# A change to a kernel

A Trainium2 kernel in Tile. Each change is traced through the code before it is run; then its result is given, and at the end why.

## The inputs

From the reference program:

~~~python
D_MODEL = 1024
BATCH = 1
SEQ = 1024
DEPTH = 1
CTX_LEN = 256
GRID_W = 64
EPS = 1e-6
HG_HEADS = 4
HG_DK = 128
HG_DV = 128
HG_KEY_WIDTH = HG_HEADS * HG_DK
HG_WIDTH = HG_HEADS * HG_DV
HG_CHUNK = 16
CM_CHUNK = 128
CM_GROUPS = 4
CM_WIDTH = 512
CM_GROUP_DIM = CM_WIDTH // CM_GROUPS
ROWS_PER_CHUNK = CM_CHUNK // GRID_W
SPLIT_IDX = (HG_KEY_WIDTH, 2 * HG_KEY_WIDTH, 3 * HG_KEY_WIDTH, 3 * HG_KEY_WIDTH + HG_WIDTH,
             3 * HG_KEY_WIDTH + 2 * HG_WIDTH, 3 * HG_KEY_WIDTH + 2 * HG_WIDTH + 2 * CM_WIDTH)
D_IN = 3 * HG_KEY_WIDTH + 2 * HG_WIDTH + 2 * CM_WIDTH + 2 * D_MODEL
N_EXPERTS = 64
TOP_K = 8
N_EXPERT_GROUPS = 8
TOPK_GROUPS = 4
D_EXPERT = 256
D_SHARED = 256
ROUTED_SCALE = 2.5
MOE_BLOCK = 256
kernel_name = 'hybrid_hgrn2_chunkmlp_moe_prefix_dit'
_drawn_inputs = setup_inputs
def setup_inputs(seed: int = 0) -> dict:
    key = jax.random.key(seed)
    ks = jax.random.split(key, 26)
    def nrm(k, shape, scale):
        return jax.random.normal(k, shape, jnp.float32) * scale
    def gain(k, shape):
        return 1.0 + nrm(k, shape, 0.05)
    D = D_MODEL
    return {
        'x': nrm(ks[0], (BATCH, SEQ, D), 1.0),
        'c': nrm(ks[1], (BATCH, D), 1.0),
        'ctx': nrm(ks[2], (BATCH, CTX_LEN, D), 1.0),
        'c_ctx': nrm(ks[3], (D,), 1.0),
        'w_ada': nrm(ks[4], (DEPTH, D, 6 * D), 0.5 * D ** -0.5),
        'b_ada': nrm(ks[5], (DEPTH, 6 * D), 0.02),
        'g_pre_mix': gain(ks[6], (DEPTH, D)),
        'g_post_mix': gain(ks[7], (DEPTH, D)),
        'g_pre_ffn': gain(ks[8], (DEPTH, D)),
        'g_post_ffn': gain(ks[9], (DEPTH, D)),
        'w_in': nrm(ks[10], (DEPTH, D, D_IN), D ** -0.5),
        'lb_logits': nrm(ks[11], (2, DEPTH + 1, HG_KEY_WIDTH), 0.1),
        'g_hgrn_out': gain(ks[12], (DEPTH, HG_DV)),
        'cm_ln_g': gain(ks[13], (DEPTH, CM_WIDTH)),
        'cm_ln_b': nrm(ks[14], (DEPTH, CM_WIDTH), 0.02),
        'w_spatial': nrm(ks[15], (DEPTH, CM_GROUPS, CM_CHUNK, CM_CHUNK), CM_CHUNK ** -0.5),
        'b_spatial': 1.0 + nrm(ks[16], (DEPTH, CM_CHUNK, CM_GROUPS), 0.1),
        'w_branch_a': nrm(ks[17], (DEPTH, HG_WIDTH, D), HG_WIDTH ** -0.5),
        'w_branch_b': nrm(ks[18], (DEPTH, CM_WIDTH, D), CM_WIDTH ** -0.5),
        'w_out': nrm(ks[19], (DEPTH, D, D), D ** -0.5),
        'w_router': nrm(ks[20], (DEPTH, D, N_EXPERTS), D ** -0.5),
        'b_router': nrm(ks[21], (DEPTH, N_EXPERTS), 0.01),
        'w_expert_gu': nrm(ks[22], (DEPTH, N_EXPERTS, D, 2 * D_EXPERT), D ** -0.5),
        'w_expert_down': nrm(ks[23], (DEPTH, N_EXPERTS, D_EXPERT, D), D_EXPERT ** -0.5),
        'w_shared_gu': nrm(ks[24], (DEPTH, D, 2 * D_SHARED), D ** -0.5),
        'w_shared_down': nrm(ks[25], (DEPTH, D_SHARED, D), D_SHARED ** -0.5),
    }
def setup_inputs(seed=0):
    import zlib
    import numpy as np
    out = dict(_drawn_inputs(seed))
    spreads = {}
    factors = {'ctx': 8.0, 'c_ctx': 8.0, 'g_post_ffn': 3.779, 'lb_logits': 6.965, 'cm_ln_b': 4.69}
    for name, (base, spread) in spreads.items():
        noise = np.random.default_rng([zlib.crc32(name.encode()), seed]).standard_normal(out[name].shape)
        drawn = base * np.exp(spread * noise) if base else spread * noise
        out[name] = jnp.asarray(drawn.astype(out[name].dtype))
    for name, factor in factors.items():
        out[name] = (out[name] * factor).astype(out[name].dtype)
    return out
~~~

## The kernel

This version passes the check below. Parts that the changes do not touch are left out, as marked.

~~~python
from contextlib import ExitStack
import concourse.bass as bass
import concourse.tile as tile
from concourse import mybir
from concourse.bass import ds
from concourse.masks import make_identity
from concourse._compat import with_exitstack
F32 = mybir.dt.float32
F32R = mybir.dt.float32r
F16 = mybir.dt.float16
BF16 = mybir.dt.bfloat16
I32 = mybir.dt.int32
AF = mybir.ActivationFunctionType
OP = mybir.AluOpType
AX = mybir.AxisListType
PSUM = bass.MemoryType.PSUM
DRAM = bass.MemoryType.DRAM
P = 128
D = 1024
T = 1024
L = 256
NH = 4
KB = D // P
# ... lines 24 to 27 left out
C_Q, C_FF, C_FB, C_I, C_G, C_U, C_V, C_GA, C_GB = 0, 512, 1024, 1536, 2048, 2560, 3072, 3584, 4608
@with_exitstack
def layer(ctx: ExitStack, tc, x, c, cx, c_ctx, w_ada, b_ada, g_pre_mix, g_post_mix, g_pre_ffn, g_post_ffn, w_in,
          lb_logits, g_hgrn_out, cm_ln_g, cm_ln_b, w_spatial, b_spatial, w_branch_a, w_branch_b,
          w_out, w_router, b_router, w_expert_gu, w_expert_down, w_shared_gu, w_shared_down, out, dbg=None):
    nc = tc.nc
    V, A, G, TE, SP = nc.vector, nc.scalar, nc.gpsimd, nc.tensor, nc.sync
    x, cx = x[0], cx[0]
    w_ada, w_in, w_out = w_ada[0], w_in[0], w_out[0]
    wba, wbb = w_branch_a[0], w_branch_b[0]
    def dump(name, ap, idx=None):
        if dbg and name in dbg:
            d = dbg[name]
            SP.dma_start(d if idx is None else d[idx], ap)
    cp = ctx.enter_context(tc.tile_pool(name="const", bufs=1))
    ph1 = ExitStack()
    c1 = ph1.enter_context(tc.tile_pool(name="const1", bufs=1))
    ident = cp.tile([P, P], F32, name="ident")
    make_identity(nc, ident)
# ... lines 47 to 61 left out
    with tc.tile_pool(name="setup", bufs=1) as sp_:
# ... lines 63 to 71 left out
        V.tensor_scalar(c16i, colI, 4, None, op0=OP.arith_shift_right)
# ... lines 73 to 75 left out
        V.tensor_tensor(ge, ge, c16, op=OP.mult)
# ... lines 77 to 80 left out
    vt = c1.tile([P, 64], F32, name="vt")
    scl = c1.tile([P, KB, 2], F32, name="scl")
    A1 = c1.tile([P, KB, 2], F32, name="A1")
    B1 = c1.tile([P, KB, 2], F32, name="B1")
    lbp = c1.tile([P, 8], F32, name="lbp")
    lbm = c1.tile([P, 8], F32, name="lbm")
    gout = c1.tile([P, 1], F32, name="gout")
    def rsqrt(pool, ss, n, mul, nm):
        v = pool.tile([P, n], F32, name=f"rv{nm}", tag="rv", bufs=3)
        i = pool.tile([P, n], I32, name=f"ri{nm}", tag="ri", bufs=3)
        y = pool.tile([P, n], F32, name=f"ry{nm}", tag="ry", bufs=4)
        t = pool.tile([P, n], F32, name=f"rt{nm}", tag="rt", bufs=3)
        V.tensor_scalar(v, ss, mul, EPS, op0=OP.mult, op1=OP.add)
        V.tensor_scalar(i, v.bitcast(I32), 1, None, op0=OP.arith_shift_right)
        V.tensor_scalar(y.bitcast(I32), i, -1.0, float(0x5F3759DF), op0=OP.mult, op1=OP.add)
        for _ in range(3):
            V.tensor_tensor(t, y, y, op=OP.mult)
            V.scalar_tensor_tensor(t, t, -0.5, v, op0=OP.mult, op1=OP.mult)
            V.scalar_tensor_tensor(y, t, 1.5, y, op0=OP.add, op1=OP.mult)
        return y
    def split(h, l, src, heng="act"):
        if heng == "act":
            A.copy(h, src)
        else:
            V.tensor_copy(h, src)
        V.tensor_sub(l, src, h.bitcast(F32))
    def mm3(ps, terms):
        n = len(terms)
        for i, (ah, al, bh, bl) in enumerate(terms):
            TE.matmul(ps, ah, bh, start=(i == 0), stop=False)
            TE.matmul(ps, ah, bl, start=False, stop=False)
# ... lines 112 to 136 stand in the diff
    sg_ = t2("sg_", (P, 16))
    A.activation(sg_, vt[:, 0:16], AF.Sigmoid)
    V.tensor_tensor(scl.rearrange("p k s -> p s k"), vt[:, 0:16].rearrange("p (s k) -> p s k", s=2),
                    sg_.rearrange("p (s k) -> p s k", s=2), op=OP.mult)
    lbv = vt[:, 40:56].rearrange("p (a b k) -> p a b k", a=2, b=2)
    lm = t2("lm", (P, 8))
    lmv = lm.rearrange("p (a k) -> p a k", a=2)
    V.tensor_tensor(lmv, lbv[:, :, 0, :], lbv[:, :, 1, :], op=OP.max)
    le = t2("le", (P, 2, 8))
    for b in range(2):
        V.tensor_tensor(le[:, b].rearrange("p (a k) -> p a k", a=2), lbv[:, :, b, :], lmv, op=OP.subtract)
    A.activation(le, le, AF.Exp)
    V.tensor_tensor(lm, le[:, 0], le[:, 1], op=OP.add)
# ... lines 150 to 169 stand in the diff
            xs = []
            for hf in range(2):
                xq = t2(f"x{sn}{i}{hf}")
                SP.dma_start(xq, src[r0 + i * P:r0 + (i + 1) * P, hf * 512:(hf + 1) * 512])
                xs.append(xq)
            sq = t2(f"sq{sn}{i}")
            s2 = t2(f"s2{sn}{i}", (P, 2))
            for hf in range(2):
                A.activation(sq, xs[hf], AF.Square, accum_out=s2[:, hf:hf + 1])
            V.tensor_tensor(ss[:, i:i + 1], s2[:, 0:1], s2[:, 1:2], op=OP.add)
            xt.append(xs)
        rs = rsqrt(pp, ss[:, 0:nt], nt, 1.0 / D, f"x{sn}")
# ... lines 182 to 187 stand in the diff
        else:
            hs2 = [t2(f"hh{sn}{k}", (P, 2, 256), F32R) for k in range(KB // 2)]
            ls2 = [t2(f"hl{sn}{k}", (P, 2, 256), F32R) for k in range(KB // 2)]
            hs = [hs2[k // 2][:, k % 2] for k in range(KB)]
            ls = [ls2[k // 2][:, k % 2] for k in range(KB)]
        for k in range(KB):
            pt = ptr(f"pt{sn}{k}")
            for i in range(nt):
                TE.transpose(pt[:, i * P:(i + 1) * P], xt[i][k // 4][:, (k % 4) * P:(k % 4 + 1) * P], ident)
            f = t2(f"f{sn}{k}")
            A.activation(f[:, 0:n], pt[:, 0:n], AF.Identity, bias=B1[:, k, s:s + 1], scale=A1[:, k, s:s + 1])
            V.tensor_copy(hs[k], f[:, 0:n])
            V.tensor_sub(ls[k], f[:, 0:n], hs[k].bitcast(F32))
# ... lines 201 to 206 stand in the diff
            raw = pp.tile([P, 2, 512], F32, name=f"wr{nm}{kp}", tag="wr", bufs=3)
            SP.dma_start(raw, w_in[kp * 256:(kp + 1) * 256, col:col + 512].rearrange("(k p) f -> p k f", p=P))
            for j in range(2):
                h, l = t2(f"w{nm}h{kp}{j}", dt=F32R), t2(f"w{nm}l{kp}{j}", dt=F32R)
                split(h, l, raw[:, j])
                r.append((h, l))
        return r
    def narrow(w, col, nm, nk=KB):
        raw = pp.tile([P, nk, P], F32, name=f"wr{nm}", tag="wr", bufs=3)
        SP.dma_start(raw, w[:, col:col + P].rearrange("(k p) f -> p k f", p=P))
        h = pp.tile([P, nk, P], F32R, name=f"wh{nm}", tag="wh", bufs=2)
        l = pp.tile([P, nk, P], F32R, name=f"wl{nm}", tag="wl", bufs=2)
        split(h, l, raw)
        return h, l
    def tokrows(w, si, i, nm):
        ps = pmm(f"ps{nm}")
        mm3(ps, [(hh[si][k][:, i * P:(i + 1) * P], hl[si][k][:, i * P:(i + 1) * P], w[k][0], w[k][1])
                 for k in range(KB)])
        return ps
    def featrows(hw, si, nm):
        n = 512 if si < 2 else 256
        ps = pmm(f"ps{nm}")
        mm3(ps[:, 0:n], [(hw[0][:, k], hw[1][:, k], hh[si][k], hl[si][k]) for k in range(KB)])
# ... lines 230 to 244 stand in the diff
            n = 512 if si < 2 else 256
            ps = featrows(hw, si, f"{nm}{h}{si}")
            s = pj(f"s{nm}{h}{si}", n)
            A.activation(s, ps, AF.Sigmoid)
            if nm[0] == "f":
                m = pj(f"m{nm}{h}{si}", n)
                A.activation(m, ps, AF.Sigmoid, scale=-1.0)
                r[nm, si] = (s, m)
            else:
                V.tensor_tensor(s, s, ps, op=OP.mult)
                r[nm, si] = s
    def proj(h):
        r = {}
        for nm, col in (("q", C_Q), ("f0", C_FF), ("f1", C_FB), ("g", C_G)):
            project(nm, col, h, (0, 1), r)
        return r
    def bc16(ap):
        return ap
    def gates(h, d, si, pr):
        n = 512 if si < 2 else 256
        nsb, nch = n // P, n // 16
        sp, sm = pr[f"f{d}", si]
        ix = d * 4 + h
        lbP, lbM = lbp[:, ix:ix + 1], lbm[:, ix:ix + 1]
        nm = f"{h}{d}{si}"
        A.activation(sp, sp, AF.Ln, bias=lbP, scale=lbM)
        cc = t2(f"cc{nm}", (P, n))
# ... lines 272 to 279 left out
        X = pp.tile([P, 4 * nch + nsb], F32, name=f"X{nm}", tag="X", bufs=8)
        In = pp.tile([P, nch], F32, name=f"In{nm}", tag="In", bufs=2)
# ... lines 282 to 290 left out
        V.tensor_tensor(b8(FK), tot.unsqueeze(2).broadcast_to((P, nsb, 8)), In8, op=OP.subtract)
# ... lines 292 to 294 left out
        if need:
            V.tensor_tensor(FQ, In, Tl, op=OP.subtract)
            p3 = In8[:, :, 3 if d == 0 else 4].unsqueeze(2).broadcast_to((P, nsb, 4))
            kh = slice(0, 4) if d == 0 else slice(4, 8)
            qh = slice(4, 8) if d == 0 else slice(0, 4)
# ... lines 300 to 305 left out
            A.activation(X, X, AF.Exp)
        else:
            A.activation(X[:, nch:2 * nch], FK, AF.Exp)
            A.activation(Xt, Xt, AF.Exp)
        bc = lambda a: a.unsqueeze(2).broadcast_to((P, nch, 16))
        e = t2(f"el{nm}", (P, n))
        V.tensor_tensor(ch(e), bc(Tl), c3, op=OP.subtract)
        A.activation(e, e, AF.Exp)
        V.scalar_tensor_tensor(e, sm, lbM, e, op0=OP.mult, op1=OP.mult)
        ke = e
        kI = t2(f"kI{nm}", (P, n))
        V.tensor_tensor(ch(kI), ch(ke), bc(FK), op=OP.mult)
        r = dict(kI=kI, tot=Xt)
        if need:
            q = pr["q", si]
# ... lines 321 to 323 left out
            A.activation(kd, dm, AF.Exp, scale=-1.0)
            A.activation(dm, dm, AF.Exp)
            A.activation(cc, cc, AF.Exp)
            V.scalar_tensor_tensor(kd, sm, lbM, kd, op0=OP.mult, op1=OP.mult)
# ... lines 328 to 344 left out
    def kTrans(h, d, si, g):
        nsb = 4 if si < 2 else 2
        pt = ptr(f"pk{h}{d}{si}")
        for s in range(nsb):
            TE.transpose(pt[:, s * P:(s + 1) * P], g["kI"][:, s * P:(s + 1) * P], ident)
        kt = t2(f"kt{h}{d}{si}", (P, nsb * P))
        A.copy(kt, pt[:, 0:nsb * P])
        return kt
    def scores(h, si, gf, gb):
        at = phg(f"at{h}{si}")
        dp = phg(f"dp{h}{si}", (P, 2, 4, 32))
# ... lines 356 to 376 left out
        A.copy(at_s, at)
# ... lines 378 to 382 left out
        A.copy(dg[:, 1], dp[:, 1])
        av = at_s.rearrange("p (s b j) -> p s b j", s=4, b=4)
        m = lambda t: t.rearrange("p (b j) -> p b j", b=4).unsqueeze(1).broadcast_to((P, 4, 4, 32))
        dv = lambda i: dg[:, i].unsqueeze(2).broadcast_to((P, 4, 4, 32))
        V.copy_predicated(av, m(triF), dv(0))
        V.copy_predicated(av, m(lowS), dv(1))
        return at_s
    dr = ctx.enter_context(tc.tile_pool(name="dram", bufs=1, space=DRAM))
    asp = dr.tile([512, T], F32, name="asp")
    marks = {}
    def hgrn(h, pr):
        g, kt = {}, {}
        hs = slice(h * P, (h + 1) * P)
        ats = []
        for si in range(2):
            for d in range(2):
                g[d, si] = gates(h, d, si, pr)
                kt[d, si] = kTrans(h, d, si, g[d, si])
            ats.append(scores(h, si, g[0, si], g[1, si]))
        S = {}
        for d in range(2):
            for si in range(2):
                S[d, si] = t2(f"S{h}{d}{si}")
            lat = [(i // 4, i % 4) for i in range(8)]
            if d == 1:
                lat = lat[::-1]
            si, b = lat[0]
# ... lines 410 to 416 stand in the diff
                prev = o
        for si in range(2):
            po = phg(f"po{h}{si}")
            for b in range(4):
                bs = slice(b * P, (b + 1) * P)
                TE.matmul(po[:, bs], ats[si][:, bs], v_lat[si * 4 + b][:, hs], start=True, stop=False)
                TE.matmul(po[:, bs], g[0, si]["qI"][:, bs], S[0, si][:, bs], start=False, stop=False)
                TE.matmul(po[:, bs], g[1, si]["qI"][:, bs], S[1, si][:, bs], start=False, stop=True)
            on = t2(f"on{h}{si}")
            ss = pp.tile([P, 4], F32, name=f"hss{h}{si}", tag="hss", bufs=2)
            for b in range(4):
                bs = slice(b * P, (b + 1) * P)
                A.activation(on[:, bs], po[:, bs], AF.Square, accum_out=ss[:, b:b + 1])
            rs = rsqrt(pp, ss, 4, 1.0 / P, f"h{h}{si}")
            for b in range(4):
                bs = slice(b * P, (b + 1) * P)
                V.tensor_scalar(on[:, bs], po[:, bs], rs[:, b:b + 1], None, op0=OP.mult)
            pt = ptr(f"pa{h}{si}")
            for b in range(4):
                bs = slice(b * P, (b + 1) * P)
                TE.transpose(pt[:, bs], on[:, bs], ident)
            a = on
            V.scalar_tensor_tensor(a, pt, gout, pr["g", si], op0=OP.mult, op1=OP.mult)
            dump("aT", a, (hs, slice(si * 512, si * 512 + 512)))
            marks['asp'] = SP.dma_start(asp[hs, si * 512:si * 512 + 512], a)
    s_ctx = {}
    def context():
        for h in range(NH):
            for d in range(2):
                r = {}
                project(f"f{d}", (C_FF, C_FB)[d], h, (2,), r)
                g = gates(h, d, 2, r)
                kt = kTrans(h, d, 2, g)
# ... lines 450 to 456 stand in the diff
                    else:
                        V.scalar_tensor_tensor(st, prev, g["tot"][:, b:b + 1], pu, op0=OP.mult, op1=OP.add)
                    prev = st
                s_ctx[h, d] = st
                dump("sctx", st, d * 4 + h)
    bT = {}
    def spatial():
        wst = t2("wst", (P, 4, P))
        bzp = phg("bzp", (P, 4, P))
        bbc = t2("bbc")
        SP.dma_start(bbc, cm_ln_b[0:1, :].broadcast_to((P, 512)))
        bsc = pp.tile([P, 4], F32, name="bsc", tag="bsc")
        SP.dma_start(bsc, b_spatial[0])
        wsp = t2("wsp", (P, 4, P))
        SP.dma_start(wsp, w_spatial[0].rearrange("g p q -> p g q"))
        pw = ptr("pw", (P, 4, P))
        for g in range(4):
            TE.transpose(pw[:, g], wsp[:, g], ident)
        A.copy(wst, pw)
        for g in range(4):
            dg = t2(f"bsd{g}", (P, P))
            V.tensor_scalar(dg, ident, bsc[:, g:g + 1], None, op0=OP.mult)
            TE.matmul(bzp[:, g], bbc[:, g * P:(g + 1) * P], wst[:, g], start=True, stop=False)
            TE.matmul(bzp[:, g], ones, dg, start=False, stop=True)
        bz = t2("bz", (P, 4, P))
        A.copy(bz, bzp)
        wv = wide(C_V, "cv")
        vn = []
        for si in range(2):
            for i in range(4):
                ps = tokrows(wv, si, i, f"cv{si}{i}")
                va = t2(f"va{si}{i}")
                A.activation(va, ps, AF.Gelu_apprx_tanh)
                st = pp.tile([P, 6], F32, name=f"bst{si}{i}", tag="bst", bufs=2)
                ag = pp.tile([P, 2], F32, name=f"bag{si}{i}", tag="bag", bufs=2)
                V.bn_stats(st, va)
                V.bn_aggr(ag, st)
                rs = rsqrt(pp, ag[:, 1:2], 1, 1.0, f"l{si}{i}")
                V.tensor_scalar(va, va, ag[:, 0:1], rs, op0=OP.subtract, op1=OP.mult)
                vn.append(va)
        for g in range(4):
            hw = narrow(w_in, C_U + g * P, f"u{g}")
            for si in range(2):
                pz = phg(f"pz{g}{si}")
                for i in range(4):
                    TE.matmul(pz[:, i * P:(i + 1) * P], vn[si * 4 + i][:, g * P:(g + 1) * P], wst[:, g], start=True, stop=True)
                z = t2(f"z{g}{si}")
                V.scalar_tensor_tensor(z.rearrange("p (n q) -> p n q", n=4), pz.rearrange("p (n q) -> p n q", n=4),
                                       vt[:, 56 + g:57 + g], bz[:, g].unsqueeze(1).broadcast_to((P, 4, P)),
                                       op0=OP.mult, op1=OP.add)
                ps = featrows(hw, si, f"u{g}{si}")
                u = t2(f"u{g}{si}")
                A.activation(u, ps, AF.Gelu_apprx_tanh)
                V.tensor_tensor(z, z, u, op=OP.mult)
                bh, bl = t2(f"bh{g}{si}", dt=F32R), t2(f"bl{g}{si}", dt=F32R)
                split(bh, bl, z)
                dump("bT", z, (slice(g * P, (g + 1) * P), slice(si * 512, si * 512 + 512)))
                bT[g, si] = (bh, bl)
    ysp = dr.tile([D, T], F32, name="ysp")
    def branch_b():
        for j in range(KB):
            wg = narrow(w_in, C_GB + j * P, f"gb{j}")
            wb = narrow(wbb, j * P, f"bb{j}", 4)
            for si in range(2):
                ps = featrows(wg, si, f"gb{j}{si}")
                s = t2(f"sgb{j}{si}")
                A.activation(s, ps, AF.Sigmoid)
# ... lines 524 to 557 stand in the diff
                split(yh, yl, s)
                yT[j, si] = (yh, yl)
    arow = dr.tile([4, D], F32, name="arow")
    def ada_rows():
        for m in range(8):
            co = 2048 + m * 512
            acc = t2(f"ac{m}")
            for kp in range(4):
                raw = pp.tile([P, 2, 512], F32, name=f"wr_ad{m}{kp}", tag="wr", bufs=3)
                SP.dma_start(raw, w_ada[kp * 256:(kp + 1) * 256, co:co + 512].rearrange("(k p) f -> p k f", p=P))
                for j in range(2):
                    sk = scl[:, kp * 2 + j, 0:1]
                    if kp + j == 0:
                        V.tensor_scalar(acc, raw[:, j], sk, None, op0=OP.mult)
                    else:
                        V.scalar_tensor_tensor(acc, raw[:, j], sk, acc, op0=OP.mult, op1=OP.add)
            ps = ptr(f"pad{m}")
            TE.matmul(ps, ones, acc, start=True, stop=True)
            bb = pp.tile([P, 512], F32, name=f"bad{m}", tag="bb", bufs=1)
            SP.dma_start(bb, b_ada[0:1, co:co + 512].broadcast_to((P, 512)))
            o = acc
            V.tensor_tensor(o, ps, bb, op=OP.add)
            gv = {0: g_post_mix, 2: g_pre_ffn, 3: g_post_ffn}.get(m // 2)
            if gv is not None:
                gb = bb
                SP.dma_start(gb, gv[0:1, (m % 2) * 512:(m % 2 + 1) * 512].broadcast_to((P, 512)))
                V.scalar_tensor_tensor(o, o, 1.0 if m // 2 == 2 else 0.0, gb, op0=OP.add, op1=OP.mult)
            SP.dma_start(arow[m // 2:m // 2 + 1, (m % 2) * 512:(m % 2 + 1) * 512], o[0:1, :])
    def arow_load(dst, i):
        SP.dma_start(dst, arow[i:i + 1, :].broadcast_to((P, D)))
    HX = D + NE
    h2x = dr.tile([T, HX], F32, name="h2x")
    x1d = dr.tile([T, D], F32, name="x1d")
# ... lines 591 to 597 stand in the diff
                r = pp.tile([P, D], F32, name=f"arow{i}", tag=tg, bufs=2)
                arow_load(r, i)
                l += [r[:, 0:512], r[:, 512:1024]]
        wo = []
        for k in range(KB):
            raw = pp.tile([P, 2, 512], F32, name=f"wro{k}", tag="wr", bufs=3)
            SP.dma_start(raw, w_out[k * P:(k + 1) * P, :].rearrange("p (h f) -> p h f", h=2))
            hs = []
            for hf in range(2):
                h, l = t2(f"woh{k}{hf}", dt=F32R), t2(f"wol{k}{hf}", dt=F32R)
                split(h, l, raw[:, hf])
                hs.append((h, l))
            wo.append(hs)
        wr = pj("wrt").rearrange("p (k e) -> p k e", k=KB)
        with tc.issue_after(mk):
            SP.dma_start(wr, w_router[0].rearrange("(k p) e -> p k e", p=P))
        zt = t2("zt")
# ... lines 615 to 624 stand in the diff
            sq = pj(f"ysq{i}")
            for hf in range(2):
                A.activation(sq, ps[hf], AF.Square, accum_out=s2[:, hf:hf + 1])
# ... lines 628 to 679 stand in the diff
    idx = cp.tile([P, NTT], I32, name="idx")
    eid = cp.tile([P, NE], I32, name="eid")
    rank = cp.tile([P, NE], F32, name="rank")
    ove = cp.tile([P, NOV], I32, name="ove")
    ovs = cp.tile([P, NOV], F32, name="ovs")
    novi = cp.tile([P, 1], I32, name="novi")
    def rtile(nm, shape, dt=F32, tag=None):
        return rp.tile(list(shape), dt, name=nm, tag=tag or nm)
    small = rps.tile([P, 512], F32, name="small")
    soff = [0]
    def rpsum(rows, cols):
        o = soff[0]
        soff[0] += cols
        return small[0:rows, o:o + cols]
    F = KB * NE
    brb = rtile("brb", (P, NE))
    SP.dma_start(brb, b_router[0:1, :].broadcast_to((P, NE)))
    sel = rtile("sel", (P, KB, NE))
    V.tensor_tensor(sel, sc, brb.unsqueeze(1).broadcast_to((P, KB, NE)), op=OP.add)
    s8 = sel.rearrange("p i (g j) -> p (i g) j", j=8)
    n, hi, lo = 4, None, None
    ah, bh_ = s8[:, :, 0:4], s8[:, :, 4:8]
    hi = rtile("hi4", (P, 64, 4))
    lo = rtile("lo4", (P, 64, 4))
    V.tensor_tensor(hi, ah, bh_, op=OP.max)
    V.tensor_tensor(lo, ah, bh_, op=OP.min)
    for n in (2, 1):
        h_, l_, m_ = rtile(f"hi{n}", (P, 64, n)), rtile(f"lo{n}", (P, 64, n)), rtile(f"mi{n}", (P, 64, n))
# ... lines 708 to 710 left out
        V.tensor_tensor(l_, l_, m_, op=OP.max)
# ... lines 712 to 720 left out
    V.tensor_tensor(ga_, gb_, ga_, op=OP.is_lt)
# ... lines 722 to 725 left out
    V.tensor_tensor(gt, o_, m_, op=OP.is_gt)
    V.tensor_tensor(eq, o_, m_, op=OP.is_equal)
    V.tensor_tensor(eq, eq, ltm.unsqueeze(1).broadcast_to(r4), op=OP.mult)
    V.tensor_tensor(gt, gt, eq, op=OP.add)
# ... lines 730 to 732 left out
    V.tensor_scalar(gm, gr, 4.0, None, op0=OP.is_lt)
# ... lines 734 to 742 left out
    V.tensor_tensor(mask, rep, sm_, op=OP.not_equal)
# ... lines 744 to 753 left out
    pos = rps.tile([P, KB, NE], F32, name="pos")
    TE.matmul(pos, ust, mbf, start=True, stop=False)
# ... lines 756 to 770 left out
    V.tensor_scalar(rd, ident[0:NE, 0:NE], rc, None, op0=OP.mult)
# ... lines 772 to 779 left out
    TE.matmul(pei, ebc, psl, start=True, stop=True)
    V.tensor_copy(eid, pei)
    def stairs(dst, tmp, first, f):
        for n_, nn in enumerate(STEPS):
# ... lines 784 to 789 left out
    V.tensor_scalar(bas, bas, 128.0, None, op0=OP.mult)
    V.tensor_scalar(cap, cap, 128.0, None, op0=OP.mult)
    ov, ovi, nb, ob = rtile("ov", (P, NE)), rtile("ovi", (P, NE), I32), rtile("nb", (P, NE)), rtile("ob", (P, NE))
    V.tensor_tensor(ov, cnt, cap, op=OP.subtract)
    V.tensor_scalar(ovi, ov, 0.0, 127.0, op0=OP.max, op1=OP.add)
    V.tensor_scalar(ovi, ovi, 7, None, op0=OP.arith_shift_right)
    V.tensor_copy(nb, ovi)
    V.tensor_tensor_scan(ob, one_r, nb, 0.0, op0=OP.mult, op1=OP.add)
    V.tensor_copy(novi[:, 0:1], ob[:, NE - 1:NE])
    V.tensor_tensor(ob, ob, nb, op=OP.subtract)
    jmp = rtile("jmp", (P, NE))
    V.tensor_scalar(jmp, ob, 128.0, float(NT_STATIC * 128), op0=OP.mult, op1=OP.add)
    V.tensor_tensor(jmp, jmp, cap, op=OP.subtract)
    V.tensor_tensor(jmp, jmp, bas, op=OP.subtract)
    bt = lambda a: a.unsqueeze(1).broadcast_to((P, KB, NE))
    dst = rtile("dst", (P, KB, NE), tag="gt")
    V.tensor_tensor(dst, pos, bt(cap), op=OP.is_ge)
    V.tensor_tensor(dst, dst, bt(jmp), op=OP.mult)
    V.tensor_tensor(dst, dst, bt(bas), op=OP.add)
    V.scalar_tensor_tensor(dst, pos, 1.0, dst, op0=OP.add, op1=OP.add)
    V.tensor_tensor(dst, dst, mask, op=OP.mult)
# ... lines 811 to 816 left out
    V.tensor_scalar(d2, di, 7, None, op0=OP.arith_shift_right)
    V.tensor_copy(da, d2)
    V.tensor_scalar(d2, di, 127, None, op0=OP.bitwise_and)
# ... lines 820 to 822 left out
    V.tensor_scalar(tid, tid, 1.0, None, op0=OP.add)
# ... lines 824 to 828 left out
    for i in range(KB):
        for k in range(8):
            j = i * 8 + k
            ba = rp.tile([P, NTT], F16, name=f"oa{j}", tag="oa", bufs=4)
            bb = rp.tile([P, P], F16, name=f"ob{j}", tag="obx", bufs=4)
# ... lines 834 to 837 left out
    V.tensor_scalar(dmy, pF[:, 0:1], float(T + 1), None, op0=OP.add)
    emp = rtile("emp", (P, NTT))
    V.tensor_scalar(emp, pix, 0.0, dmy, op0=OP.is_equal, op1=OP.mult)
# ... lines 841 to 850 left out
    V.tensor_tensor(jg, jg, jl, op=OP.mult)
    poe = rpsum(P, NOV)
    TE.matmul(poe, ebc, jg, start=True, stop=True)
# ... lines 854 to 857 left out
    TE.matmul(pos_, rbc, jg, start=True, stop=True)
    V.tensor_copy(ovs, pos_)
    ws = rtile("ws", (P, KB, NE), tag="eq")
    V.tensor_tensor(ws, sc, mask, op=OP.mult)
# ... lines 862 to 864 left out
    V.tensor_scalar(wsum, wsum, 2.5, None, op0=OP.mult)
    V.tensor_tensor(ws, ws, wsum.unsqueeze(2).broadcast_to((P, KB, NE)), op=OP.mult)
    SP.dma_start(h2x[:, D:HX].rearrange("(i p) e -> p i e", p=P), ws)
    dump("idx", idx)
    dump("eid", eid)
    dump("ws", ws)
    dump("novi", novi)
    NG = 3
    gxs = [ep.tile([P, HX], F32, name=f"gx{i}") for i in range(NG)]
    for t in gxs:
        G.memset(t, 0.0)
    epsg = lambda nm: eps.tile([P, 512], F32, name=nm, tag="g", bufs=2)
    epst = lambda nm: eps.tile([P, 512], F32, name=nm, tag="t", bufs=2)
    epsd = lambda nm: eps.tile([P, 512], F32, name=nm, tag="d", bufs=2)
    def load_expert(gu, down, nm):
        wg, wd = [], {}
        for kp in range(6):
            raw = ep.tile([P, 2, 512], F32, name=f"er{nm}{kp}", tag="er", bufs=7)
            if kp < 4:
                last = SP.dma_start(raw, gu(kp * 256, 256).rearrange("o (k p) f -> p (o k) f", p=P))
            else:
                last = SP.dma_start(raw, down((kp - 4) * P, P).rearrange("o p (h f) -> p (o h) f", h=2))
            h = ep.tile([P, 2, 512], F32R, name=f"eh{nm}{kp}", tag="eh", bufs=12)
            l = ep.tile([P, 2, 512], F32R, name=f"el{nm}{kp}", tag="el", bufs=12)
            split(h, l, raw)
            for j in range(2):
                if kp < 4:
                    wg.append((h[:, j], l[:, j]))
                else:
                    wd[kp - 4, j] = (h[:, j], l[:, j])
        marks[nm] = last.ins
# ... lines 896 to 899 left out
    def ffn_up(gx, wg, nm):
        xh, xl = [], []
        for hf in range(2):
            pt = epst(f"px{nm}{hf}")
            for k in range(4):
                TE.transpose(pt[:, k * P:(k + 1) * P], gx[:, hf * 512 + k * P:hf * 512 + (k + 1) * P], ident)
            h = ep.tile([P, 4, P], F32R, name=f"xh{nm}{hf}", tag="xh", bufs=4)
            l = ep.tile([P, 4, P], F32R, name=f"xl{nm}{hf}", tag="xl", bufs=4)
            split(h, l, pt.rearrange("p (k t) -> p k t", k=4))
# ... lines 909 to 912 left out
        a = ep.tile([P, 256], F32, name=f"sw{nm}", tag="sw", bufs=2)
        A.activation(a, pg[:, 0:256], AF.Silu)
        V.tensor_tensor(a, a, pg[:, 256:512], op=OP.mult)
        return a
    def ffn_down(a, wd, scale, nm):
        pt = epst(f"pt{nm}")
        for k in range(2):
            TE.transpose(pt[:, k * P:(k + 1) * P], a[:, k * P:(k + 1) * P], ident)
        ah = ep.tile([P, 2, P], F32R, name=f"swh{nm}", tag="swh", bufs=2)
        al = ep.tile([P, 2, P], F32R, name=f"swl{nm}", tag="swl", bufs=2)
        p2 = pt[:, 0:256].rearrange("p (k t) -> p k t", k=2)
        A.copy(ah, p2)
        V.tensor_tensor(al, p2, ah.bitcast(F32), op=OP.subtract)
        y = ep.tile([P, D], F32, name=f"y{nm}", tag="y", bufs=2)
        for hf in range(2):
            pd = epsd(f"pd{nm}{hf}")
            mm3(pd, [(ah[:, k], al[:, k]) + wd[k, hf] for k in range(2)])
            A.activation(y[:, hf * 512:hf * 512 + 512], pd, AF.Copy, scale=scale)
        return y
    gcount = [0]
    def tile_up(icol, slot, wg, nm):
        gx = gxs[gcount[0] % NG]
        gcount[0] += 1
        G.indirect_dma_start(out=gx, out_offset=None, in_=h2x, in_offset=bass.IndirectOffsetOnAxis(ap=icol, axis=0),
                             bounds_check=T - 1, oob_is_err=False)
        wt = ep.tile([P, 1], F32, name=f"wt{nm}", tag="wt", bufs=4)
        wj = ep.tile([P, NE], F32, name=f"wj{nm}", tag="wj", bufs=2)
        V.scalar_tensor_tensor(wj, rank, slot, gx[:, D:HX], op0=OP.is_equal, op1=OP.mult, accum_out=wt)
# ... lines 941 to 953 left out
    for i in range(8):
        gx = gxs[i % NG]
        SP.dma_start(gx[:, 0:D], h2x[i * P:(i + 1) * P, 0:D])
        a = ffn_up(gx, swg, f"s{i}")
        flush(0)
        pend.append(lambda i=i, a=a: shared_down(i, a))
    rt.close()
    ntile = [1 + sum(s < n_ for n_ in STEPS) for s in range(NE)]
    first = [sum(ntile[:s]) for s in range(NE)]
    heavy, light = list(range(0, 32)), list(range(32, 64))
    order = [s for p_ in zip(heavy, light) for s in p_]
    for n_, s in enumerate(order):
        with tc.issue_after(marks[f"{order[n_ - 2]}" if n_ > 1 else "s"]):
            reg = SP.value_load(eid[0:1, s:s + 1], min_val=0, max_val=NE - 1)
        wg, wd = dyn_expert(reg, f"{s}")
        for j in range(ntile[s]):
# ... lines 970 to 972 left out
            pend.append(lambda ic=ic, a=a, wt=wt, wd=wd, nm=f"{s}_{j}": tile_down(ic, a, wt, wd, nm))
    flush(0)
    nov = nc.values_load(novi[0:1, 0:1], min_val=0, max_val=NOV)
    with tc.For_i(0, nov, 1) as it:
        reg = SP.value_load(ove[0:1, ds(it, 1)], min_val=0, max_val=NE - 1)
        wg, wd = dyn_expert(reg, "o")
        ic = ep.tile([P, 1], I32, name="ic")
        V.tensor_copy(ic, idx[:, ds(it + NT_STATIC, 1)])
        so = ep.tile([P, 1], F32, name="so")
# ... lines 982 to 984 left out
    ex.close()
    with tc.tile_pool(name="fin", bufs=1) as fp:
        g2 = fp.tile([P, D], F32, name="g2")
        arow_load(g2, 3)
        for i in range(8):
            rs_ = slice(i * P, (i + 1) * P)
            f = fp.tile([P, D], F32, name=f"f{i}", tag="f", bufs=3)
            SP.dma_start(f, acc[rs_])
            dump("f", f, rs_)
            x1 = fp.tile([P, D], F32, name=f"fx{i}", tag="fx", bufs=3)
            SP.dma_start(x1, x1d[rs_])
            sq = fp.tile([P, D], F32, name=f"fq{i}", tag="fq", bufs=2)
            ss = fp.tile([P, 1], F32, name=f"fs{i}", tag="fs", bufs=2)
            A.activation(sq, f, AF.Square, accum_out=ss)
            rs = rsqrt(fp, ss, 1, 1.0 / D, f"f{i}")
            V.scalar_tensor_tensor(f, f, rs, g2, op0=OP.mult, op1=OP.mult)
            V.tensor_tensor(f, f, x1, op=OP.add)
            SP.dma_start(out[0, rs_], f)
_INS = ["x", "c", "ctx", "c_ctx", "w_ada", "b_ada", "g_pre_mix", "g_post_mix", "g_pre_ffn", "g_post_ffn", "w_in",
        "lb_logits", "g_hgrn_out", "cm_ln_g", "cm_ln_b", "w_spatial", "b_spatial", "w_branch_a", "w_branch_b",
        "w_out", "w_router", "b_router", "w_expert_gu", "w_expert_down", "w_shared_gu", "w_shared_down"]
def kernel(**inputs):
    import numpy as _np
    import concourse.bacc as _bacc
    from concourse.bass_utils import run_bass_kernel_spmd as _run
    nc = _bacc.Bacc("TRN2", target_bir_lowering=False, num_devices=1)
    arrays, args = {}, []
    for name in _INS:
        a = _np.ascontiguousarray(inputs[name])
# ... lines 1014 to 1020 stand in the diff
~~~

## The check

Each version is built for the chip and then run in the instruction-level simulator with its race detector on. The run must end, and the outputs must be finite and agree with the reference within bounds. A version can fail by a data race, a semaphore race, a deadlock, NaN or inf, wrong values, a read of memory that it has not written, or a refusal by the build. The simulator fills memory that was never written with NaN and refuses most reads of bytes that still belong to an earlier tile. Tile gives a tile its slot at its first write; tiles of one tag take their slots in the order in which the code first writes them, while other ready work may be reordered; a deadlock over slots is found when the kernel is built.

## Change 1, to the kernel above

~~~diff
--- before.py
+++ after.py
@@ -112,25 +112,25 @@
             TE.matmul(ps, al, bh, start=False, stop=(i == n - 1))
     pp = ph1.enter_context(tc.tile_pool(name="p1", bufs=1))
     psp = ph1.enter_context(tc.tile_pool(name="ps1", bufs=1, space=PSUM))
-    NT2 = 65
+    NT2 = 62
     N4 = 2
     def t2(nm, shape=(P, 512), dt=F32):
         return pp.tile(list(shape), dt, name=nm, tag="t2", bufs=NT2)
     def pmm(nm, shape=(P, 512)):
-        return psp.tile(list(shape), F32, name=nm, tag="mm", bufs=3)
+        return psp.tile(list(shape), F32, name=nm, tag="mm", bufs=4)
     def ptr(nm, shape=(P, 512)):
         return psp.tile(list(shape), F32, name=nm, tag="tr", bufs=2)
     def phg(nm, shape=(P, 512)):
-        return psp.tile(list(shape), F32, name=nm, tag="hg", bufs=3)
+        return psp.tile(list(shape), F32, name=nm, tag="hg", bufs=2)
     vrow = t2("vrow", (64, P))
-    SP.dma_start(vrow[0:8], c.rearrange("o (k p) -> (o k) p", p=P))
-    SP.dma_start(vrow[8:16], c_ctx.rearrange("(k p) -> k p", p=P))
-    SP.dma_start(vrow[16:24], g_pre_mix.rearrange("o (k p) -> (o k) p", p=P))
-    SP.dma_start(vrow[24:40], b_ada[:, 0:2048].rearrange("o (k p) -> (o k) p", p=P))
-    SP.dma_start(vrow[40:56], lb_logits.rearrange("a b (k p) -> (a b k) p", p=P))
-    SP.dma_start(vrow[56:60], cm_ln_g.rearrange("o (k p) -> (o k) p", p=P))
-    SP.dma_start(vrow[60:64], cm_ln_b.rearrange("o (k p) -> (o k) p", p=P))
-    SP.dma_start(gout, g_hgrn_out.rearrange("o p -> p o"))
+    A.dma_start(vrow[0:8], c.rearrange("o (k p) -> (o k) p", p=P))
+    A.dma_start(vrow[8:16], c_ctx.rearrange("(k p) -> k p", p=P))
+    A.dma_start(vrow[16:24], g_pre_mix.rearrange("o (k p) -> (o k) p", p=P))
+    A.dma_start(vrow[24:40], b_ada[:, 0:2048].rearrange("o (k p) -> (o k) p", p=P))
+    A.dma_start(vrow[40:56], lb_logits.rearrange("a b (k p) -> (a b k) p", p=P))
+    A.dma_start(vrow[56:60], cm_ln_g.rearrange("o (k p) -> (o k) p", p=P))
+    A.dma_start(vrow[60:64], cm_ln_b.rearrange("o (k p) -> (o k) p", p=P))
+    A.dma_start(gout, g_hgrn_out.rearrange("o p -> p o"))
     pv = ptr("pv", (P, 64))
     TE.transpose(pv, vrow, ident[0:64, 0:64])
     V.tensor_copy(vt, pv)
@@ -150,20 +150,29 @@
     V.reciprocal(lm, lm)
     V.tensor_tensor(lbp, le[:, 0], lm, op=OP.mult)
     V.tensor_scalar(lbm, lbp, -1.0, 1.0, op0=OP.mult, op1=OP.add)
-    pada = phg("pada", (P, 16, 2))
-    for j in range(16):
-        wa = pp.tile([P, KB, P], F32, name=f"wa{j}", tag="wr", bufs=3)
-        SP.dma_start(wa, w_ada[:, j * P:(j + 1) * P].rearrange("(k p) f -> p k f", p=P))
-        for k in range(KB):
-            TE.matmul(pada[:, j], wa[:, k], scl[:, k], start=(k == 0), stop=(k == KB - 1))
-    for s in range(2):
-        V.tensor_tensor(B1[:, :, s], pada[:, 0:8, s], vt[:, 24:32], op=OP.add)
-        V.tensor_tensor(A1[:, :, s], pada[:, 8:16, s], vt[:, 32:40], op=OP.add)
-        V.scalar_tensor_tensor(A1[:, :, s], A1[:, :, s], 1.0, vt[:, 16:24], op0=OP.add, op1=OP.mult)
+    mrow = [t2(f"mrow{m}", (2, 512)) for m in range(4)]
+    def ada_first(ms):
+        for m in ms:
+            ps = phg(f"pad_{m}", (2, 512))
+            for k in range(KB):
+                wa = t2(f"wa{m}{k}")
+                SP.dma_start(wa, w_ada[k * P:(k + 1) * P, m * 512:(m + 1) * 512])
+                TE.matmul(ps, scl[:, k], wa, start=(k == 0), stop=(k == KB - 1))
+            A.copy(mrow[m], ps)
+    def ada_cols(hf):
+        pada = ptr(f"pada{hf}", (P, 2, 4, 2))
+        ks = slice(hf * 4, hf * 4 + 4)
+        for w_ in range(2):
+            for j in range(4):
+                TE.transpose(pada[:, w_, j], mrow[w_ * 2 + hf][:, j * P:(j + 1) * P], ident[0:2, 0:2])
+        for s in range(2):
+            V.tensor_tensor(B1[:, ks, s], pada[:, 0, :, s], vt[:, 24 + hf * 4:28 + hf * 4], op=OP.add)
+            V.tensor_tensor(A1[:, ks, s], pada[:, 1, :, s], vt[:, 32 + hf * 4:36 + hf * 4], op=OP.add)
+            V.scalar_tensor_tensor(A1[:, ks, s], A1[:, ks, s], 1.0, vt[:, 16 + hf * 4:20 + hf * 4], op0=OP.add, op1=OP.mult)
     SEG = [("a", x, 0, 4, 0), ("b", x, 512, 4, 0), ("c", cx, 0, 2, 1)]
     hh, hl = [], []
-    for si, (sn, src, r0, nt, s) in enumerate(SEG):
-        n = nt * P
+    def seg_norm(si):
+        sn, src, r0, nt, s = SEG[si]
         ss = t2(f"ss{sn}", (P, 4))
         xt = []
         for i in range(nt):
@@ -182,6 +191,10 @@
         for i in range(nt):
             for hf in range(2):
                 G.tensor_scalar(xt[i][hf], xt[i][hf], rs[:, i:i + 1], None, op0=OP.mult)
+        return xt
+    def seg_mod(si, xt):
+        sn, src, r0, nt, s = SEG[si]
+        n = nt * P
         if nt == 4:
             hs = [t2(f"hh{sn}{k}", (P, 512), F32R) for k in range(KB)]
             ls = [t2(f"hl{sn}{k}", (P, 512), F32R) for k in range(KB)]
@@ -201,6 +214,12 @@
             dump("hT", f[:, 0:n], (slice(k * P, (k + 1) * P), slice([0, 512, 1024][si], [0, 512, 1024][si] + n)))
         hh.append(hs)
         hl.append(ls)
+    xt0 = seg_norm(0)
+    ada_first((0, 2))
+    ada_cols(0)
+    ada_first((1, 3))
+    ada_cols(1)
+    seg_mod(0, xt0)
     def wide(col, nm):
         r = []
         for kp in range(4):
@@ -230,15 +249,20 @@
         return ps[:, 0:n]
     wi = wide(C_I, "i")
     vv = []
-    for si, i in [(0, 0), (0, 1), (0, 2), (0, 3), (1, 0), (1, 1), (1, 2), (1, 3), (2, 0), (2, 1)]:
-        ps = tokrows(wi, si, i, f"v{si}{i}")
-        t = t2(f"v{si}{i}")
-        A.copy(t, ps)
-        vv.append(t)
-        dump("v", t, slice(len(vv) * P - P, len(vv) * P))
+    def values(si):
+        for i in range(SEG[si][3]):
+            ps = tokrows(wi, si, i, f"v{si}{i}")
+            t = t2(f"v{si}{i}")
+            A.copy(t, ps)
+            vv.append(t)
+            dump("v", t, slice(len(vv) * P - P, len(vv) * P))
+    values(0)
+    for si in (1, 2):
+        seg_mod(si, seg_norm(si))
+        values(si)
     v_lat, v_ctx = vv[0:8], vv[8:10]
     def pj(nm, n=512):
-        return pp.tile([P, n], F32, name=nm, tag="pj", bufs=14)
+        return pp.tile([P, n], F32, name=nm, tag="pj", bufs=17)
     def project(nm, col, h, segs, r):
         hw = narrow(w_in, col + h * P, f"{nm}{h}{segs[0]}")
         for si in segs:
@@ -410,7 +434,7 @@
             prev = S[d, si][:, b * P:(b + 1) * P]
             V.tensor_copy(prev, s_ctx[h, d])
             for (si, b), (so, bo) in zip(lat[:-1], lat[1:]):
-                pu = phg(f"pu{h}{d}{si}{b}", (P, P))
+                pu = ptr(f"pu{h}{d}{si}{b}", (P, P))
                 TE.matmul(pu, kt[d, si][:, b * P:(b + 1) * P], v_lat[si * 4 + b][:, hs], start=True, stop=True)
                 o = S[d, so][:, bo * P:(bo + 1) * P]
                 V.scalar_tensor_tensor(o, prev, g[d, si]["tot"][:, b:b + 1], pu, op0=OP.mult, op1=OP.add)
@@ -450,7 +474,7 @@
                 prev = None
                 st = pp.tile([P, P], F32, name=f"sx{h}{d}", tag="sx", bufs=8)
                 for b in ((0, 1) if d == 0 else (1, 0)):
-                    pu = phg(f"pux{h}{d}{b}", (P, P))
+                    pu = ptr(f"pux{h}{d}{b}", (P, P))
                     TE.matmul(pu, kt[:, b * P:(b + 1) * P], v_ctx[b][:, h * P:(h + 1) * P], start=True, stop=True)
                     if prev is None:
                         V.tensor_copy(st, pu)
@@ -524,34 +548,37 @@
                 pb = pmm(f"pb{j}{si}")
                 mm3(pb, [(wb[0][:, g], wb[1][:, g]) + bT[g, si] for g in range(4)])
                 V.tensor_tensor(s, s, pb, op=OP.mult)
-                SP.dma_start(ysp[j * P:(j + 1) * P, si * 512:si * 512 + 512], s)
+                marks["ysp"] = SP.dma_start(ysp[j * P:(j + 1) * P, si * 512:si * 512 + 512], s)
     yT = {}
-    def branch_a():
-        sga = {}
+    gsp = dr.tile([D, T], F32, name="gsp")
+    def gates_a():
         for j in range(KB):
             wg = narrow(w_in, C_GA + j * P, f"ga{j}")
             for si in range(2):
                 ps = featrows(wg, si, f"ga{j}{si}")
                 s = t2(f"sga{j}{si}")
                 A.activation(s, ps, AF.Sigmoid)
-                sga[j, si] = s
+                SP.dma_start(gsp[j * P:(j + 1) * P, si * 512:si * 512 + 512], s)
+    def branch_a():
         aT = []
-        for h in range(NH):
-            for si in range(2):
-                a = t2(f"a{h}{si}")
-                SP.dma_start(a, asp[h * P:(h + 1) * P, si * 512:si * 512 + 512])
-                ah, al = t2(f"ah{h}{si}", dt=F32R), t2(f"al{h}{si}", dt=F32R)
-                split(ah, al, a)
-                aT.append((ah, al))
+        mk = marks["ysp"].ins
+        with tc.issue_after(mk):
+            for h in range(NH):
+                for si in range(2):
+                    a = t2(f"a{h}{si}")
+                    SP.dma_start(a, asp[h * P:(h + 1) * P, si * 512:si * 512 + 512])
+                    ah, al = t2(f"ah{h}{si}", dt=F32R), t2(f"al{h}{si}", dt=F32R)
+                    split(ah, al, a)
+                    aT.append((ah, al))
         for j in range(KB):
             wa = narrow(wba, j * P, f"ba{j}", 4)
             for si in range(2):
-                yb = pj(f"yb{j}{si}")
-                with tc.issue_after(marks["asp"].ins):
+                yb, s = pj(f"yb{j}{si}"), pj(f"sga_{j}{si}")
+                with tc.issue_after(mk):
                     SP.dma_start(yb, ysp[j * P:(j + 1) * P, si * 512:si * 512 + 512])
+                    SP.dma_start(s, gsp[j * P:(j + 1) * P, si * 512:si * 512 + 512])
                 pa = pmm(f"pba{j}{si}")
                 mm3(pa, [(wa[0][:, h], wa[1][:, h]) + aT[h * 2 + si] for h in range(NH)])
-                s = sga[j, si]
                 V.tensor_tensor(s, s, pa, op=OP.mult)
                 V.tensor_tensor(s, s, yb, op=OP.add)
                 yh, yl = t2(f"yh{j}{si}", dt=F32R), t2(f"yl{j}{si}", dt=F32R)
@@ -591,7 +618,7 @@
     acc = dr.tile([T + P, D], F32, name="acc")
     sc = cp.tile([P, KB, NE], F32, name="sc")
     def second():
-        mk = marks["asp"].ins
+        mk = marks["ysp"].ins
         P1, B2, A2 = [], [], []
         with tc.issue_after(mk):
             for i, (l, tg) in enumerate(((P1, "wh"), (B2, "wl"), (A2, "wh"))):
@@ -615,10 +642,10 @@
         V.memset(zt, 0.0)
         for hf in range(2):
             SP.dma_start(acc[T:T + P, hf * 512:hf * 512 + 512], zt)
-        for i in range(8):
+        def project_out(i):
             si, b = i // 4, i % 4
             bs = slice(b * P, (b + 1) * P)
-            ps = [pmm(f"po{i}0"), phg(f"po{i}1")]
+            ps = [pmm(f"po{i}{hf}") for hf in range(2)]
             for hf in range(2):
                 mm3(ps[hf], [(yT[k, si][0][:, bs], yT[k, si][1][:, bs]) + wo[k][hf] for k in range(KB)])
             s2 = pp.tile([P, 2], F32, name=f"ys{i}", tag="ys", bufs=2)
@@ -628,52 +655,63 @@
             V.tensor_tensor(s2[:, 0:1], s2[:, 0:1], s2[:, 1:2], op=OP.add)
             rs = rsqrt(pp, s2[:, 0:1], 1, 1.0 / D, f"y{i}")
             s3 = pp.tile([P, 2], F32, name=f"yt{i}", tag="yt", bufs=2)
-            x1 = []
+            h2 = []
             for hf in range(2):
+                cs = slice(hf * 512, hf * 512 + 512)
                 xi = pj(f"xi{i}{hf}")
                 with tc.issue_after(mk):
-                    SP.dma_start(xi, x[i * P:(i + 1) * P, hf * 512:hf * 512 + 512])
+                    SP.dma_start(xi, x[i * P:(i + 1) * P, cs])
                 x1h = pj(f"x1{i}{hf}")
                 V.scalar_tensor_tensor(x1h, ps[hf], rs, P1[hf], op0=OP.mult, op1=OP.mult)
                 V.tensor_tensor(x1h, x1h, xi, op=OP.add)
-                SP.dma_start(x1d[i * P:(i + 1) * P, hf * 512:hf * 512 + 512], x1h)
+                SP.dma_start(x1d[i * P:(i + 1) * P, cs], x1h)
                 A.activation(sq, x1h, AF.Square, accum_out=s3[:, hf:hf + 1])
-                x1.append(x1h)
+                h2.append(x1h)
             V.tensor_tensor(s3[:, 0:1], s3[:, 0:1], s3[:, 1:2], op=OP.add)
             rs = rsqrt(pp, s3[:, 0:1], 1, 1.0 / D, f"z{i}")
+            for hf in range(2):
+                cs = slice(hf * 512, hf * 512 + 512)
+                V.scalar_tensor_tensor(h2[hf], h2[hf], rs, A2[hf], op0=OP.mult, op1=OP.mult)
+                V.tensor_tensor(h2[hf], h2[hf], B2[hf], op=OP.add)
+                SP.dma_start(h2x[i * P:(i + 1) * P, cs], h2[hf])
+                dump("h2", h2[hf], (slice(i * P, (i + 1) * P), cs))
+            return h2
+        def route_in(i, h2):
             pr = phg(f"pr{i}", (P, NE))
             for hf in range(2):
-                h2 = x1[hf]
-                V.scalar_tensor_tensor(h2, x1[hf], rs, A2[hf], op0=OP.mult, op1=OP.mult)
-                V.tensor_tensor(h2, h2, B2[hf], op=OP.add)
-                SP.dma_start(h2x[i * P:(i + 1) * P, hf * 512:hf * 512 + 512], h2)
-                dump("h2", h2, (slice(i * P, (i + 1) * P), slice(hf * 512, hf * 512 + 512)))
                 pt = ptr(f"ph{i}{hf}")
                 for k in range(4):
-                    TE.transpose(pt[:, k * P:(k + 1) * P], h2[:, k * P:(k + 1) * P], ident)
+                    TE.transpose(pt[:, k * P:(k + 1) * P], h2[hf][:, k * P:(k + 1) * P], ident)
                 f = pj(f"h2T{i}{hf}")
                 A.copy(f, pt)
                 for k in range(4):
                     TE.matmul(pr, f[:, k * P:(k + 1) * P], wr[:, hf * 4 + k], start=(hf + k == 0), stop=(hf == 1 and k == 3))
             A.activation(sc[:, i], pr, AF.Sigmoid)
+        prev = None
+        for i in range(8):
+            cur = project_out(i)
+            if prev:
+                route_in(i - 1, prev)
+            prev = cur
+        route_in(7, prev)
+    pr = proj(0)
     context()
+    for h in range(NH):
+        hgrn(h, pr)
+        pr = proj(h + 1) if h + 1 < NH else None
+    gates_a()
     spatial()
-    pr = proj(0)
     branch_b()
-    for h in range(NH):
-        nx = proj(h + 1) if h + 1 < NH else None
-        hgrn(h, pr)
-        pr = nx
     ada_rows()
     branch_a()
     second()
     ph1.close()
     ex = ExitStack()
-    ep = ex.enter_context(tc.tile_pool(name="ex", bufs=1))
-    eps = ex.enter_context(tc.tile_pool(name="eps", bufs=1, space=PSUM))
+    ep = ex.enter_context(tc.tile_pool(name="ex", bufs=1, reuse_waits="tile"))
+    eps = ex.enter_context(tc.tile_pool(name="eps", bufs=1, space=PSUM, reuse_waits="tile"))
     rt = ExitStack()
-    rp = rt.enter_context(tc.tile_pool(name="route", bufs=1))
-    rps = rt.enter_context(tc.tile_pool(name="rps", bufs=1, space=PSUM))
+    rp = rt.enter_context(tc.tile_pool(name="route", bufs=1, reuse_waits="tile"))
+    rps = rt.enter_context(tc.tile_pool(name="rps", bufs=1, space=PSUM, reuse_waits="tile"))
     kp_ = cp
     NOV = 64
     NTT = NT_STATIC + NOV
@@ -1014,7 +1052,7 @@
         arrays[f"in_{name}_dram"] = a
         args.append(nc.dram_tensor(f"in_{name}_dram", a.shape, mybir.dt.from_np(a.dtype), kind="ExternalInput").ap())
     args.append(nc.dram_tensor("out_0_dram", (1, T, D), F32, kind="ExternalOutput").ap())
-    with tile.TileContext(nc) as tc:
+    with tile.TileContext(nc, schedule_with_timeline_sim=True) as tc:
         layer(tc, *args)
     r = _run(nc, [arrays], core_ids=[0])
     return r.results[0]["out_0_dram"]
~~~

### Trace

1. Hunks in order.
   - Tags: `t2` goes 65 to 62, PSUM `mm` 3 to 4, `hg` 3 to 2, `tr` stays 2. The `vrow` and `gout` loads move to the ACT queue.
   - Ada: `pada` in `hg` fed by `wr` tiles becomes `mrow` (4 t2), `wa{m}{k}` (t2), `pad_` (hg), and transposes into `pada{hf}` (tr).
   - Segment loop: split into `seg_norm` and `seg_mod`. Segment 0 runs first, then `wi`, `values(0)`, and for 1 and 2 norm, mod, values.
   - `pj`: 14 to 17. `pu` and `pux` move from `hg` to `tr`.
   - `branch_b` sets `marks["ysp"]`. `gates_a` spills to the new DRAM tile `gsp`, and `branch_a` reloads from it under `issue_after`.
   - `second`: split into `project_out` and `route_in`, one trip apart. `po{i}1` moves from `hg` to `mm`.
   - Order: `proj(0)`, `context`, the heads, `gates_a`, `spatial`, `branch_b`, `ada_rows`, `branch_a`, `second`.
   - Four pools gain `reuse_waits="tile"`. TileContext gains `schedule_with_timeline_sim=True`.

2. Space. A t2 slot and a pj slot are each 512 x 4 = 2048 bytes. Before, 65 + 14 = 79 slots; after, 62 + 17 = 79. SBUF does not grow. PSUM is 4 + 2 + 2 = 8 banks, as 3 + 2 + 3 was. Both fit as before.

3. The ACT-queue loads are plain copies into SBUF, and the Trainium skill's page on DMA allows ACT as an HWDGE issuer. `TE.transpose(pv, vrow, ...)` reads the same tile, so Tile orders it. This closes.

4. Ada operands. `TE.matmul(ps, scl[:, k], wa, ...)` has stationary [128, 2] and moving [128, 512], so its output is [2, 512], one bank. `mrow[m]` is [2, 512]. Its transpose reads [2, 128] against `ident[0:2, 0:2]` and gives [128, 2]. `pada[:, w_, j]` has that shape. For `hf=0`, `mrow[0]` (columns 0 to 511) and `mrow[2]` (1024 to 1535) are read, written by `ada_first((0, 2))`. For `hf=1` the rows are 1 and 3. The offsets 24+4hf, 32+4hf and 16+4hf match the old columns. The values agree.

5. Does t2 hold out in the first part? `seg_norm(0)` leaves 8 `x` tiles. The four `mrow` and the in-flight `wa` stay far below 62. `seg_mod(0)` leaves 8 `hha` + 8 `hla` = 16. No shortage here.

6. `wi = wide(C_I, "i")`: 4 trips of kp, 2 of j, an `h` and an `l` each, gives 16 t2 tiles. `values(0)` adds `v00` to `v03`. Live: 16 + 16 + 4 = 36. `wi` remains live because `tokrows(wi, si, i, ...)` comes again for si 1 and 2.

7. Segment 1. The 8 `xb` tiles come in. At k=3, 36 + 8 x + 8 hh/hl + 1 f = 53. At k=7 the first-half `x` tiles are free: 36 + 4 + 16 + 1 = 57. This fits in 62. After `values(1)` the live set is 32 hh/hl + 16 wi + 8 v = 56.

8. Segment 2 starts with six slots free. In `seg_norm(2)`, trip i=0 takes `xc00`, `xc01`, `sq`, `s2` and `ss`: 61. After it `sq` and `s2` are free, leaving `xc00`, `xc01`, `ss`: 59. Trip i=1 loads `xc10` and `xc11`: 61. Then `A.activation(sq, xs[hf], AF.Square, accum_out=s2[:, hf:hf + 1])` first-writes two tiles at once, needing 63 slots. `xc00` and `xc01` await `G.tensor_scalar` with `rs`, which needs `ss[:, 1:2]`, which needs this `s2`. Could another reader free one of the 56 meanwhile?

9. Test each group.
   - The 16 `wi` tiles are last read by `tokrows(wi, 2, 1)`, whose stationary operand is `hh[2][k]`, written only in `seg_mod(2)`, after the blocked norm.
   - The 32 hh/hl tiles of segments 0 and 1 are read again by `featrows` in `proj`, `gates_a`, `spatial` and `branch_b`; the late ones need t2 tiles (`sga`, `va`, `u`) whose first writes stand behind the blocked one in the tag's order.
   - The 8 `v` tiles are last read by the `po` matmuls, which need `S` tiles and `s_ctx`. Those need t2 tiles of `gates` and segment 2 itself.

   Nothing can release a slot.

10. Could reordering relax this, by leaving some `v1*` unwritten? No: `v10` to `v13` are t2 tiles first written before `xc00` in the code, and the tag keeps that order. Only matmuls may run ahead, into the four `mm` slots.

11. Cross-check with the passing order. There 40 hh/hl + 16 wi + 8 v = 64, and `v20` makes 65, which fits 65. The last token matmuls can also run ahead through `mm` and free `wi`. Norms there ran with no `wi` or `v` alive. So the counting method agrees with the passing constant.

12. A second bound without the norm: `seg_mod(2)` must hold all of `hhc` and `hlc`, 4 + 4 double tiles, before the last `wi` reader can run. 56 + 8 = 64, and `f` with the remaining `x` tiles come on top. That also exceeds 62. The shortage does not rest on the `sq`/`s2` detail.

13. Remaining places.
   - `pj` at 17: one `proj` makes 2 + 4 + 4 + 2 = 12 kept tiles, plus context's `s` and `m`, 14 in all.
   - `pu` in `tr`: each is read by V straight after its matmul, so two slots rotate.
   - `scores` uses two `hg` tiles, `at` and `dp`, and there are two slots.
   - `spatial` holds `bzp` in `hg` and copies it out before `pz`.
   - `gsp` and `ysp` are DRAM tiles written before their reads, and Tile tracks them.
   - `project_out` keeps two `h2` pj tiles per trip over one trip, about 4 + xi + sq + `wrt` + f, under 17.
   - `reuse_waits` and the timeline option are builder matters that the printed lines do not show.

14. Weighing. Values and operands look sound, and the space is unchanged. The t2 tag is short at the second trip of `seg_norm(2)`, with 63 tiles needed against 62, and again in `seg_mod(2)`. The release of `wi` waits on segment 2, and segment 2 waits on slots. This holds on every schedule and is met when the build allots slots, before any simulated value. The forecast is a slot deadlock.

Verdict before the run: it deadlocks (chance of passing: 5 in 100).

### Result

The version deadlocked.

~~~text
DeadlockException: Deadlock detected!
Tile bad1_6668 (needed by I-6669, InstDMACopy from kernel.py::604) is waiting for a slot of tag 'bb' of pool 'p1' (bufs=1); all of that tag's slots are held by bad0_6643.
Tile whf100_1128 (needed by I-1130, InstTensorCopy from kernel.py::103) is waiting for a slot of tag 'wh' of pool 'p1' (bufs=2); all of that tag's slots are held by whf000_1064, whq00_1002.
Tile wrf102_1315 (needed by I-1316, InstDMACopy from kernel.py::235) is waiting for a slot of tag 'wr' of pool 'p1' (bufs=3); all of that tag's slots are held by wrf002_1252, wrf100_1126, wrg00_1190.
Tile s2c1_848 (needed by I-849, InstActivation from kernel.py::187) is waiting for a slot of tag 't2' of pool 'p1' (bufs=62); all of that tag's slots are held by hha0_340, hha1_341, hha2_342, hha3_343, hha4_344, hha5_345, hha6_346, hha7_347, hhb0_637, hhb1_638, hhb2_639, hhb3_640, hhb4_641, hhb5_642, hhb6_643, hhb7_644, hla0_348, hla1_349, hla2_350, hla3_351, hla4_352, hla5_353, hla6_354, hla7_355, hlb0_645, hlb1_646, hlb2_647, hlb3_648, hlb4_649, hlb5_650, hlb6_651, hlb7_652, sqc1_847, ssc_833, v00_493, v01_520, v02_547, v03_574, v10_750, v11_777, v12_804, v13_831, wih00_430, wih01_434, wih10 [cut]
If the tiles on a line above must be live at the same time, raise bufs= for their tag or give some of them another tag.
  line 1055, in kernel: with tile.TileContext(nc, schedule_with_timeline_sim=True) as tc:
~~~

## Trying a fix

Step 8: `s2c1` finds the 62 `t2` slots held, `wih00` and `ssc` among them (list cut). Idle `pj` can lend `wide` 16 of its 17 slots. Printed `second` repeats the slip: `yT` 32 plus `wo` 32 exceed 62, so the last `wo` trip moves too.

~~~diff
--- before.py
+++ after.py
@@ -117,4 +117,6 @@
     def t2(nm, shape=(P, 512), dt=F32):
         return pp.tile(list(shape), dt, name=nm, tag="t2", bufs=NT2)
+    def pj(nm, n=512, dt=F32):
+        return pp.tile([P, n], dt, name=nm, tag="pj", bufs=17)
     def pmm(nm, shape=(P, 512)):
         return psp.tile(list(shape), F32, name=nm, tag="mm", bufs=4)
@@ -227,5 +229,5 @@
             SP.dma_start(raw, w_in[kp * 256:(kp + 1) * 256, col:col + 512].rearrange("(k p) f -> p k f", p=P))
             for j in range(2):
-                h, l = t2(f"w{nm}h{kp}{j}", dt=F32R), t2(f"w{nm}l{kp}{j}", dt=F32R)
+                h, l = pj(f"w{nm}h{kp}{j}", dt=F32R), pj(f"w{nm}l{kp}{j}", dt=F32R)
                 split(h, l, raw[:, j])
                 r.append((h, l))
@@ -262,6 +264,4 @@
         values(si)
     v_lat, v_ctx = vv[0:8], vv[8:10]
-    def pj(nm, n=512):
-        return pp.tile([P, n], F32, name=nm, tag="pj", bufs=17)
     def project(nm, col, h, segs, r):
         hw = narrow(w_in, col + h * P, f"{nm}{h}{segs[0]}")
@@ -632,5 +632,6 @@
             hs = []
             for hf in range(2):
-                h, l = t2(f"woh{k}{hf}", dt=F32R), t2(f"wol{k}{hf}", dt=F32R)
+                wt2 = pj if k == KB - 1 else t2
+                h, l = wt2(f"woh{k}{hf}", dt=F32R), wt2(f"wol{k}{hf}", dt=F32R)
                 split(h, l, raw[:, hf])
                 hs.append((h, l))
~~~

Segment 2 now starts with 40 `t2` tiles live, and after `values(2)` 50 remain. `wi` leaves `pj` before the projections need its slots, and `cv` follows the last head. In `second`, `yT` 32 and `wo` 28 make 60, with `zt` 61; `pj` carries 4 weight tiles and `wrt` beside roughly eight. Pool sizes stay the same. The risk lies in left-out tiles of `gates` and `scores` with 22 `t2` slots free, and in the scheduling options. Chance of passing: 75 in 100.

The patched version passed the check.

The run confirms that 62 `t2` and 17 `pj` slots suffice with both moves; the patched version was not run on a chip. The `second` hunk was not tested alone, and the message names only `s2c1` for `t2`, so the shortage in `second` rests on the count. The patch cures the fault and keeps the new order, but `proj(0)` must share `pj` with `wi`, and `cv` with the last head. "22 `t2` slots free" holds for the heads; `context` starts with 50 live, so 12 free.

## Why change 1 failed

A tag's slots must cover everything that stays live until the blocked first write, and the tile that it writes, unless some holder's last reader can run without that write. The tag rule and step 9's readers give this. Before the change, all three norms stood ahead of `wi`, with 65 slots. In `second`, no `po{i}1` can finish without the last `wo` pair, and every `yT` tile still has a reader behind that; there too 65 slots had been enough.

On a chip. The build stops while the instructions are being ordered, so no program exists and nothing reaches a chip.

The trace in hindsight. The forecast was right. Step 8 decided it, and step 9 showed that no reader could free a slot. The result settles its open question.

The recounts of steps 2, 6, 7, 11 and 12 hold: 79 slots, 36, 53 and 57, 65, and 64.

One printed statement is too narrow. Step 10 says that only matmuls may run ahead, but the message shows `whq00`, `whf000`, `wrg00` and `bad0` already holding slots of other tags, so later loads and weight splits ran ahead too. They free no `t2` slot, so the step's conclusion stands. Step 13 is incomplete: it counts `pj` for `project_out` but not `t2` in `second`. The second shortage in step 14, `seg_mod(2)`, is absent from the patched version: at most 40 + 8 + 4 `xc` + 1 `f` = 53. Step 13 left `reuse_waits` and the timeline option open; the deadlock did not settle them, but the patched version keeps both and passes.

To carry over. When a reordering makes weights and results live across a later load phase, or a shared tag loses slots, add up that tag's live tiles at every phase, small statistics tiles included. Then ask whether any holder's last reader can run before the blocked first write.
